# A change to a kernel

A Trainium2 kernel in Tile. Each change is traced through the code before it is run; then its result is given, and at the end why.

## The inputs

From the reference program:

~~~python
D_MODEL = 1024
BATCH = 1
SEQ = 512
DEPTH = 1
GRID_W = 64
CTX_LEN = 256
EPS = 1e-6
MLA_HEADS = 8
MLA_NOPE = 64
MLA_ROPE = 32
MLA_V_HEAD = 64
MLA_Q_LORA = 384
MLA_KV_LORA = 256
MLA_WIDTH = MLA_HEADS * MLA_V_HEAD
MLA_SCALE = (MLA_NOPE + MLA_ROPE) ** -0.5
ROPE_AXIS_DIM = MLA_ROPE // 2
ROPE_THETA = 10000.0
Q_BLOCK = 128
GLA_HEADS = 4
GLA_HEAD_K = 128
GLA_HEAD_V = 128
GLA_KEY = GLA_HEADS * GLA_HEAD_K
GLA_VALUE = GLA_HEADS * GLA_HEAD_V
GLA_QSCALE = GLA_HEAD_K ** -0.5
GATE_RANK = 16
GATE_NORM = 16.0
GLA_CHUNK = 64
D_FF = 2816
CONV_W = 3
IN_SPLITS = (MLA_Q_LORA, MLA_KV_LORA, MLA_ROPE, GLA_KEY, GLA_KEY, GLA_VALUE, GLA_VALUE, 2 * GATE_RANK, 2 * D_MODEL)
IN_COLS = sum(IN_SPLITS)
kernel_name = "hybrid_mla_gla_convglu_dit"
_drawn_inputs = setup_inputs
def setup_inputs(seed: int = 0) -> dict:
    key = jax.random.key(seed)
    ks = jax.random.split(key, 24)
    f32 = jnp.float32
    def normal(k, shape, s=1.0):
        return s * jax.random.normal(k, shape, f32)
    def dense(k, shape, fan_in, gain=1.0):
        return normal(k, shape, gain * fan_in ** -0.5)
    def norm_gain(k, shape):
        return 1.0 + normal(k, shape, 0.05)
    return {
        "x": normal(ks[0], (BATCH, SEQ, D_MODEL)),
        "c": normal(ks[1], (BATCH, D_MODEL)),
        "ctx": normal(ks[2], (BATCH, CTX_LEN, D_MODEL)),
        "c_ctx": normal(ks[3], (D_MODEL,)),
        "w_ada": dense(ks[4], (DEPTH, D_MODEL, 6 * D_MODEL), D_MODEL, 0.5),
        "b_ada": normal(ks[5], (DEPTH, 6 * D_MODEL), 0.01),
        "norm1_g": norm_gain(ks[6], (DEPTH, D_MODEL)),
        "w_in": dense(ks[7], (DEPTH, D_MODEL, IN_COLS), D_MODEL),
        "q_norm_g": norm_gain(ks[8], (DEPTH, MLA_Q_LORA)),
        "w_uq": dense(ks[9], (DEPTH, MLA_Q_LORA, MLA_HEADS * (MLA_NOPE + MLA_ROPE)), MLA_Q_LORA),
        "kv_norm_g": norm_gain(ks[10], (DEPTH, MLA_KV_LORA)),
        "w_ukv": dense(ks[11], (DEPTH, MLA_KV_LORA, MLA_HEADS * (MLA_NOPE + MLA_V_HEAD)), MLA_KV_LORA),
        "gla_w_decay": dense(ks[12], (DEPTH, 2, GATE_RANK, GLA_KEY), GATE_RANK),
        "gla_b_decay": normal(ks[13], (DEPTH, 2, GLA_KEY), 0.1),
        "gla_norm_g": norm_gain(ks[14], (DEPTH, GLA_HEAD_V)),
        "w_br_mla": dense(ks[15], (DEPTH, MLA_WIDTH, D_MODEL), MLA_WIDTH),
        "w_br_gla": dense(ks[16], (DEPTH, GLA_VALUE, D_MODEL), GLA_VALUE),
        "w_out": dense(ks[17], (DEPTH, D_MODEL, D_MODEL), D_MODEL),
        "norm2_g": norm_gain(ks[18], (DEPTH, D_MODEL)),
        "w_up": dense(ks[19], (DEPTH, D_MODEL, 2 * D_FF), D_MODEL),
        "conv_w": dense(ks[20], (DEPTH, CONV_W, CONV_W, D_FF), CONV_W * CONV_W),
        "conv_b": normal(ks[21], (DEPTH, D_FF), 0.01),
        "w_down": dense(ks[22], (DEPTH, D_FF, D_MODEL), D_FF),
        "final_g": norm_gain(ks[23], (D_MODEL,)),
    }
def setup_inputs(seed=0):
    import zlib
    import numpy as np
    out = dict(_drawn_inputs(seed))
    spreads = {}
    factors = {'ctx': 3.775,
     'c_ctx': 3.183,
     'b_ada': 5.415,
     'norm1_g': 4.866,
     'q_norm_g': 8.0,
     'w_uq': 4.111,
     'kv_norm_g': 8.0,
     'gla_w_decay': 3.211,
     'gla_b_decay': 8.0,
     'gla_norm_g': 8.0,
     'norm2_g': 3.533,
     'conv_b': 43.178}
    for name, (base, spread) in spreads.items():
        noise = np.random.default_rng([zlib.crc32(name.encode()), seed]).standard_normal(out[name].shape)
        drawn = base * np.exp(spread * noise) if base else spread * noise
        out[name] = jnp.asarray(drawn.astype(out[name].dtype))
    for name, factor in factors.items():
        out[name] = (out[name] * factor).astype(out[name].dtype)
    return out
~~~

## The kernel

This version passes the check below. Parts that the changes do not touch are left out, as marked.

~~~python
from contextlib import ExitStack
import numpy as np
import concourse.bass as bass
import concourse.tile as tile
from concourse import mybir
from concourse._compat import with_exitstack
F32 = mybir.dt.float32
F32R = mybir.dt.float32r
I32 = mybir.dt.int32
AF = mybir.ActivationFunctionType
ALU = mybir.AluOpType
AX = mybir.AxisListType
T = 512
C = 256
D = 1024
KT = 8
NH = 8
GH = 4
FF = 2816
NF = FF // 128
EPS = 1e-6
ATT_SCALE = 96.0 ** -0.5
GQ_SCALE = 128.0 ** -0.5
CQ, CKV, CKR, CGQ, CGK, CGV, CGR, CLOW, CGA, CGB = (
    0, 384, 640, 672, 1184, 1696, 2208, 2720, 2752, 3776)
ROWS = [("c", 8), ("c_ctx", 8), ("norm1_g", 8), ("b_ada", 48), ("q_norm_g", 3), ("kv_norm_g", 2),
# ... lines 27 to 32 left out
NROWS = _r
# ... lines 34 to 56 left out
NCONST = 128 * 2 + 64 + 4
@with_exitstack
def block_kernel(ctx: ExitStack, tc: tile.TileContext, p, out):
# ... lines 60 to 62 left out
        def __init__(self, name, eng):
            self.name, self.eng = name, eng
        def __getattr__(self, op):
            fn = getattr(self.eng, op)
            def call(*args, **kw):
                if self.name in behind:
                    with tc.issue_after(behind[self.name].ins):
                        return fn(*args, **kw)
                ins = fn(*args, **kw)
                return tc.keep_in_program_order(ins) if self.name in pinned else ins
            return call
    V, A, G, PE, SY = (Engine("V", nc.vector), Engine("A", nc.scalar), Engine("G", nc.gpsimd),
                       Engine("PE", nc.tensor), Engine("SY", nc.sync))
    cnt = [0]
    def tl(pool, shape, dt, tag, bufs=None):
        cnt[0] += 1
        kw = {} if bufs is None else {"bufs": bufs}
        return pool.tile(shape, dt, name=f"{tag}_{cnt[0]}", tag=tag, **kw)
    cpool = ctx.enter_context(tc.tile_pool(name="cpool", bufs=1))
    small = ctx.enter_context(tc.tile_pool(name="small", bufs=2))
    s4 = ctx.enter_context(tc.tile_pool(name="s4", bufs=30))
    st = ctx.enter_context(tc.tile_pool(name="st", bufs=4))
    psp = ctx.enter_context(tc.tile_pool(name="psp", bufs=4, space=bass.MemoryType.PSUM))
    A.preload_act_table_set("natural_log_exp_and_others")
    def pb():
        return tl(psp, [128, 512], F32, "pb", 4)
    def p2():
        return tl(psp, [128, 1024], F32, "p2", 2)
    def S4(shape, dt=F32R):
        return tl(s4, shape, dt, "s4")
    def S4f():
        return S4([128, 1024], F32)
    def sm(n, tag, bufs=2):
        return tl(small, [128, n], F32, tag, bufs)
    def raw_tile():
        return tl(st, [128, 1024], F32, "raw", 3)
    def whl():
        return tl(st, [128, 1024], F32R, "whi", 4), tl(st, [128, 1024], F32R, "wlo", 4)
    def f(ap):
        return ap.bitcast(F32)
    def tt(eng, out_, a, b, op):
        return eng.tensor_tensor(out=out_, in0=a, in1=b, op=op)
    def sub(eng, out_, a, b):
        eng.tensor_tensor(out=out_, in0=a, in1=b, op=ALU.subtract)
    def split(hi, lo, src, eng=None):
        A.copy(hi, src)
        sub(eng or G, lo, src, f(hi))
    def mm3(o, sh, sl, mh, ml, first, last):
        PE.matmul(o, lhsT=sh, rhs=mh, start=first, stop=False)
        PE.matmul(o, lhsT=sh, rhs=ml, start=False, stop=False)
        return PE.matmul(o, lhsT=sl, rhs=mh, start=False, stop=last)
    def mm(o, a, b, first=True, last=True):
        PE.matmul(o, lhsT=a, rhs=b, start=first, stop=last)
    def k3(t_, k, n):
        return t_[:, 0:k * n].rearrange("p (k n) -> p k n", k=k)
    def grp(ap, a):
        return ap.rearrange("p (a b) -> p a b", a=a)
    def rep(ap, a):
        return ap.rearrange("p (a b) -> p a b", a=1).broadcast_to([ap.shape[0], a, ap.shape[1]])
    def each(ap, n):
        return ap.rearrange("p (a b) -> p a b", b=1).broadcast_to([ap.shape[0], ap.shape[1], n])
    def rstd(ss, n, inv_n):
        v, r, t = sm(n, f"rv{n}"), sm(n, f"rr{n}"), sm(n, f"rt{n}")
        V.tensor_scalar(out=v, in0=ss, scalar1=inv_n, scalar2=EPS, op0=ALU.mult, op1=ALU.add)
        V.tensor_scalar(out=r.bitcast(I32), in0=v.bitcast(I32), scalar1=-0.5, scalar2=1597463007.0,
                        op0=ALU.mult, op1=ALU.add)
        V.tensor_scalar(out=v, in0=v, scalar1=-0.5, scalar2=None, op0=ALU.mult)
# ... lines 130 to 153 left out
    def view(name):
        return p[name][0].rearrange("(k p) n -> p k n", p=128)
# ... lines 156 to 159 left out
    def load_cols(w, c0, n=128, k0=0, k1=KT):
        r = raw_tile()
        load[0] = SY.dma_start(out=k3(r, k1 - k0, n), in_=w[:, k0:k1, c0:c0 + n])
        return r
    def split_w(r, n=1024, eng=None):
        h, l = whl()
        split(h[:, 0:n], l[:, 0:n], r[:, 0:n], eng)
        return h, l
# ... lines 168 to 181 left out
    def cols(name, j, n):
        return pcol[:, ROW0[name] + j:ROW0[name] + j + n]
    def col(name, j):
        return cols(name, j, 1)
    def mod_part(c0, acc, tile_):
        for k0 in (0, 4):
            r3 = k3(tile_(), 4, 256)
            SY.dma_start(out=r3, in_=w_ada[:, k0:k0 + 4, c0:c0 + 256])
            for k in range(4):
                c_ = csilu[:, k0 + k:k0 + k + 1]
                if k0 + k == 0:
                    V.tensor_scalar(out=acc, in0=r3[:, k, :], scalar1=c_, scalar2=None, op0=ALU.mult)
                else:
                    V.scalar_tensor_tensor(out=acc, in0=r3[:, k, :], scalar=c_, in1=acc, op0=ALU.mult, op1=ALU.add)
        return acc
    def mod_steps(c0, acc, tile_):
        r_ = [k3(tile_(), 4, 256) for _ in range(2)]
        for i in range(2):
            load[0] = SY.dma_start(out=r_[i], in_=w_ada[:, 4 * i:4 * i + 4, c0:c0 + 256])
        for k in range(KT):
            yield
            c_ = csilu[:, k:k + 1]
            if k == 0:
                V.tensor_scalar(out=acc, in0=r_[0][:, 0, :], scalar1=c_, scalar2=None, op0=ALU.mult)
            else:
                V.scalar_tensor_tensor(out=acc, in0=r_[k // 4][:, k % 4, :], scalar=c_, in1=acc, op0=ALU.mult,
                                       op1=ALU.add)
    def mod_small(acc, dst, add_cols, mul_cols):
        ps = pb()
        for i in range(2):
            mm(ps[:, i:i + 1], acc[:, i * 128:(i + 1) * 128], ones[:, 0:1])
        tt(V, dst, ps[:, 0:2], add_cols, ALU.add)
        if mul_cols is not None:
            tt(V, dst, dst, mul_cols, ALU.mult)
    def mod_fin(j, acc):
        j2 = 2 * (j % 4)
        if j < 4:
            mod_small(acc, modsh2[:, j2:j2 + 2], cols("b_ada", 24 + j2, 2), None)
        else:
            mod_small(acc, modsc2[:, j2:j2 + 2], b2sc[:, j2:j2 + 2], cols("norm2_g", j2, 2))
    def mp_tile():
        return sm(256, "mp", 2)
    def mod_bcast(acc, dst):
        ps = pb()
        mm(ps[:, 0:256], ones.broadcast_to([128, 128]), acc)
        tt(V, dst, dst, ps[:, 0:256], ALU.add)
    begun, ended = [], [0]
    def mod_begin(tile_, acc=None):
        begun.append(mod_part(3072 + len(begun) * 256, mp_tile() if acc is None else acc, tile_))
    def mod_end():
        j = ended[0]
        ended[0] += 1
        mod_fin(j, begun[j])
    hTh = [S4([128, 2, 512]) for _ in range(4)]
    hTl = [S4([128, 2, 512]) for _ in range(4)]
    cTh, cTl = [], []
    def lat(kt, a=0, n=512):
        return hTh[kt // 2][:, kt % 2, a:a + n], hTl[kt // 2][:, kt % 2, a:a + n]
    def cxt(kt, a=0, n=256):
        return cTh[kt // 4][:, kt % 4, a:a + n], cTl[kt // 4][:, kt % 4, a:a + n]
    def tok(kt, t):
        return lat(kt, t * 128, 128) if t < 4 else cxt(kt, (t - 4) * 128, 128)
    def proj(w, ps, tokens=lat, n=512):
        wh, wl = k3(w[0], 8, 128), k3(w[1], 8, 128)
        for k in range(KT):
            h_, l_ = tokens(k)
            mm3(ps[:, 0:n], wh[:, k, :], wl[:, k, :], h_, l_, k == 0, k == 7)
    LF = S4([128, 1024])
    lfs = LF[:, 0:768]
    WD = S4([128, 1024])
    wst, smask = WD[:, 0:512], f(WD)[:, 512:1024]
    oT = [None] * 4
    cstat2 = S4f()[:, 0:512]
    cstat = [grp(cstat2[:, 256 * i:256 * i + 256], KT) for i in range(2)]
    with tc.tile_pool(name="e1", bufs=1) as e1:
        def EK(n=768, dt=F32):
            return tl(e1, [128, n], dt, "kT", 4)
        def EP():
            return tl(e1, [128, 768], F32, "P", 4)
        qtab = tl(e1, [128, 512], F32, "qtab")
        X0 = tl(e1, [128, 512], F32, "X", 1)
        pk, pk2, pw = X0[:, 0:128], X0[:, 128:256], grp(X0[:, 256:512], 2)
        kcos, ksin = tl(e1, [128, 512], F32, "pl", 2), tl(e1, [128, 512], F32, "pl", 2)
        V.memset(cstat2, 0.0)
        V.memset(smask, 1.0)
        G.memset(f(wst), 0.0)
        def load_rows(eng, name, k):
            src = p[name]
            if name == "c_ctx":
                src = src.rearrange("(a b) -> a b", b=128)
            elif name == "gla_b_decay":
                src = src[0].rearrange("x (a b) -> (x a) b", b=128)
            else:
                src = src.rearrange("x (a b) -> (x a) b", b=128)
            r0 = ROW0[name]
            eng.dma_start(out=pk[r0:r0 + k, :] if r0 < NROW1 else pk2[r0 - NROW1:r0 - NROW1 + k, :], in_=src)
        ada, wraw, wj, xs, wq_raw, wkv_raw = {}, {}, {}, {}, [], []
        def load_ada(j):
            ada[j] = S4([128, 8, 128], F32), k3(raw_tile(), 8, 128)
            for i in range(2):
                SY.dma_start(out=ada[j][i], in_=w_ada[:, :, i * 1024 + j * 128:i * 1024 + j * 128 + 128])
        def load_w(j):
            wraw[j] = EK()
            SY.dma_start(out=wraw[j][:, 0:640], in_=w_in[:, j, CQ:CQ + 640])
        def load_x(t):
            xs[t] = S4([128, 1024], F32)
            src = p["x"][0, t * 128:(t + 1) * 128, :] if t < 4 else p["ctx"][0, (t - 4) * 128:(t - 3) * 128, :]
            SY.dma_start(out=xs[t], in_=src)
        def load_wq(k):
            wq_raw.append(EK())
            SY.dma_start(out=wq_raw[k], in_=w_uq[:, k, :])
        def load_wkv(k):
            wkv_raw.append(raw_tile())
            SY.dma_start(out=wkv_raw[k], in_=w_ukv[:, k, :])
        kvw = [[S4([128, 4, 256]) for _ in range(2)] for _ in range(2)]
        wpair = []
        def split_latents(j, parts=(0, 1)):
# ... lines 299 to 311 left out
        def split_wq(k):
            r3 = grp(wq_raw[k], 8)
            h_, l_ = whl()
            h3, l3 = grp(h_, 8), grp(l_, 8)
            for (a, b, c) in ((0, 96, 0), (96, 128, 64)):
                A.copy(h3[:, :, a:b], r3[:, :, c:c + b - a])
                sub(V, l3[:, :, a:b], r3[:, :, c:c + b - a], f(h3[:, :, a:b]))
            wqh.append(h3)
            wql.append(l3)
        wkv = {}
        def split_wkv(s, k):
            if k == 0:
                wkv[s] = (S4([128, 1024]), S4([128, 1024])) if s else whl()
            r4 = wkv_raw[k].rearrange("p (h s d) -> p h s d", h=8, s=2)[:, :, s, :]
            hv, lv = [grp(w[:, k * 512:(k + 1) * 512], 8) for w in wkv[s]]
            A.copy(hv, r4)
            sub(G, lv, r4, f(hv))
        def load_misc():
            src = k3(raw_tile(), 8, 128)
            SY.dma_start(out=src[:, :, 0:32], in_=w_in[:, :, CKR:CKR + 32])
            for x in range(2):
                SY.dma_start(out=src[:, :, 64 + 32 * x:80 + 32 * x], in_=w_in[:, :, CLOW + 16 * x:CLOW + 16 * x + 16])
            return src
        def split_misc(src):
            mh, ml_ = S4([128, 8, 128]), S4([128, 8, 128])
            sw_i = src[:, :, 0:32].rearrange("p k (a s d) -> p k a s d", a=2, s=2)
            sw_o = src[:, :, 32:64].rearrange("p k (a s d) -> p k a s d", a=2, s=2)
            lo_o = src[:, :, 64:128].rearrange("p k (x u d) -> p k x u d", x=2, u=2)
            for s in range(2):
                V.tensor_copy(sw_o[:, :, :, s, :], sw_i[:, :, :, 1 - s, :])
            V.tensor_copy(lo_o[:, :, :, 1, :], lo_o[:, :, :, 0, :])
            split(mh, ml_, src, V)
            return mh, ml_
        mr = []
        def misc_copy():
            mr.append(S4f())
            for d in range(2):
                A.copy(mr[0][64 * d:64 * d + 32, 0:512], mps[0][64 + 32 * d:96 + 32 * d, :])
        def misc_parts():
            for d in range(2):
                rw = slice(64 * d, 64 * d + 32)
                G.tensor_copy(lfs[rw, 0:512], mr[0][rw, 0:512])
                sub(G, lfs[64 * d + 32:64 * d + 64, 0:512], mr[0][rw, 0:512], f(lfs[rw, 0:512]))
        def decay_weights():
            r, wd2 = S4f(), S4([128, 2, 512])
            for d in range(2):
                SY.dma_start(out=r[64 * d:64 * d + 16, 0:512], in_=p["gla_w_decay"][0, d])
            for d in range(2):
                yield
                rw = slice(64 * d, 64 * d + 16)
                G.tensor_copy(wd2[rw, 0, :], r[rw, 0:512])
                yield
                sub(G, wd2[rw, 1, :], r[rw, 0:512], f(wd2[rw, 0, :]))
                for n in range(3):
                    SY.dma_start(out=f(wst)[64 * d + 16 * n:64 * d + 16 * n + 16, :], in_=f(wd2)[rw, n % 2, :])
        junk = tl(e1, [128, 1024], mybir.dt.bfloat16, "ph", 2)
        def squared(t0):
            ss = sm(2, "ssx2")
            for t in range(2):
                A.activation(junk, xs[t0 + t], AF.Square, accum_out=ss[:, t:t + 1])
            return ss
        def normalised(t, a, b):
            V.tensor_scalar(out=xs[t][:, a:b], in0=xs[t][:, a:b], scalar1=rx[t // 2][:, t % 2:t % 2 + 1], scalar2=None,
                            op0=ALU.mult)
        rx = [None, None, None]
        shc, scc = tl(small, [128, 8, 2], F32, "shc", 1), tl(small, [128, 8, 2], F32, "scc", 1)
        two, single = [p2(), p2()], [pb() for _ in range(4)]
        accK, accQ, accR, mp = *two, single[0], single[3]
        kb_ = [accK[:, 0:512], accK[:, 512:1024]]
        qb_ = [accQ[:, 0:512], accQ[:, 512:1024], accR]
        def modulation(j):
            for i in range(2):
                if j == 0 and i == 1:
                    fill(accK, 1, 128)
                for rnd in range(2):
                    for g in range(4):
                        kt = 2 * g + rnd
                        mm(mp[32 * g:32 * g + 32, 0:128], cstat[i][:, kt, :], ada[j][i][:, kt, :], (i, rnd) == (0, 0),
                           (i, rnd) == (1, 1))
            rows = EP()[:, 0:128]
            V.tensor_copy(rows, mp[:, 0:128])
            return rows
        def factors(j, rows):
            mm(mp[:, 0:4], rows, sel)
            V.tensor_scalar(out=shc[:, j, :], in0=mp[:, 0:2], scalar1=col("b_ada", j), scalar2=None, op0=ALU.add)
            V.tensor_scalar(out=scc[:, j, :], in0=mp[:, 2:4], scalar1=b1sc[:, j:j + 1], scalar2=col("norm1_g", j),
                            op0=ALU.add, op1=ALU.mult)
        tps = [0]
        def columns(j, ctx_, t0, n):
            tps[0] += not ctx_
            tp = (mp if j < 6 else single[2])[:, j % 2 * 256:j % 2 * 256 + 256] if ctx_ else single[1 + tps[0] % 2]
            for t in range(n):
                PE.transpose(tp[:, t * 128:(t + 1) * 128], xs[4 * ctx_ + t0 + t][:, j * 128:(j + 1) * 128], ident)
            return tp
        def modulated(j, ctx_, t0, n, tp):
            ht = EP()
            A.activation(ht[:, 0:128 * n], tp[:, 0:128 * n], AF.Identity, scale=scc[:, j, ctx_:ctx_ + 1],
                         bias=shc[:, j, ctx_:ctx_ + 1])
            h_, l_ = cxt(j) if ctx_ else lat(j, t0 * 128, n * 128)
            V.tensor_copy(h_, ht[:, 0:128 * n])
            sub(V, l_, ht[:, 0:128 * n], f(h_))
        def kv_w(j, k):
            return [kvw[j // 4][i][:, j % 4, k * 128:(k + 1) * 128] for i in range(2)]
        def kv_latents(j, a, b):
            h_, l_ = lat(j, a, b - a)
            for k in range(2):
                mm3(kb_[k][:, a:b], *kv_w(j, k), h_, l_, j == 0 and a == 0, j == 7)
        def q_latents(j, a, b, k0=0, k1=3):
            h_, l_ = lat(j, a, b - a)
            for k in range(k0, k1):
                ws = slice(k * 128, (k + 1) * 128)
                mm3(qb_[k][:, a:b], wj[j][0][:, ws], wj[j][1][:, ws], h_, l_, j == 0 and a == 0, j == 7)
        def fill(ps, n, width=256):
            for _ in range(n):
                mm(ps[:, 0:width], smask[:, 0:128], smask[:, 0:width])
        pinned |= {"PE", "V", "A", "G", "SY"}
        for name, k in ROWS[0:4]:
            load_rows(A, name, k)
        SY.dma_start(out=cst[:, 0:132], in_=p["consts"][:, 0:132])
        load_x(0)
        load_x(1)
        load_ada(0)
        load_w(0)
        load_x(2)
        load_x(3)
        load_ada(1)
        load_w(1)
        fill(accK, 3)
        fill(accK, 1, 128)
        ps_ = single[1]
        PE.transpose(ps_[:, 0:16], pk[0:16, :], ident[0:16, 0:16])
        fill(accK, 2)
        cc = pcol[:, 0:16]
        V.tensor_copy(cc, ps_[:, 0:16])
        se, sc_ = sm(16, "se", 1), sm(16, "sc_", 1)
        A.activation(se, cc, AF.Exp, scale=-1.0)
        V.tensor_scalar(out=se, in0=se, scalar1=1.0, scalar2=None, op0=ALU.add)
        V.reciprocal(sc_, se)
        tt(V, csilu, cc[:, 0:8], sc_[:, 0:8], ALU.mult)
        V.tensor_copy(cstat[0][:, :, 0], csilu)
        tt(V, cstat[0][:, :, 1], cc[:, 8:16], sc_[:, 8:16], ALU.mult)
        G.tensor_copy(cstat[1][:, :, 2:4], cstat[0][:, :, 0:2])
        ss = squared(0)
        PE.transpose(single[2][:, 0:NROW1], pk[0:NROW1, :], ident[0:NROW1, 0:NROW1])
        fill(accK, 1)
        V.tensor_copy(pcol[:, 16:NROW1], single[2][:, 16:NROW1])
        for dst, j in ((b1sc, 8), (b2sc, 32)):
# ... lines 459 to 493 left out
        def extra_loads(j):
# ... lines 495 to 501 left out
            elif j == 2:
# ... lines 503 to 505 left out
                load_x(5)
                SY.dma_start(out=cst[:, 132:NCONST], in_=p["consts"][:, 132:NCONST])
            elif j == 3:
                load_ada(6)
# ... lines 510 to 512 left out
            elif j == 4:
                for k in range(2):
                    load_wq(k)
                SY.dma_start(out=qtab, in_=p["consts"][:, NCONST:NCONST + 512])
                SY.dma_start(out=kcos[0:64, :], in_=p["consts"][0:64, NCONST + 512:NCONST + 1024])
                SY.dma_start(out=ksin[0:64, :], in_=p["consts"][64:128, NCONST + 512:NCONST + 1024])
                mraw_.append(load_misc())
                load_wq(2)
                for k in range(2):
                    load_wkv(k)
        def context(a, b):
            tp = [columns(kt, 1, 0, 2) for kt in range(a, b)]
            for kt in range(a, b):
                modulated(kt, 1, 0, 2, tp[kt - a])
        mraw_, ssc = [], sm(2, "ssx2")
        for j in range(1, 8):
# ... lines 529 to 563 left out
            elif j == 6:
                split_wq(0)
        pinned.discard("SY")
        def spread(ps, r_, n):
            for t in range(n):
                mm(ps[:, t * 128:(t + 1) * 128], r_[:, t:t + 1].broadcast_to([128, 128]), ident)
        def totals(ss, sq, n):
            for t in range(n):
                for i, s_ in enumerate(sq):
                    mm(ss[:, t:t + 1], s_[:, t * 128:(t + 1) * 128], ones[:, 0:1], i == 0, i == len(sq) - 1)
        def scaled(v, ss, width):
            V.tensor_scalar(out=v, in0=ss, scalar1=-0.5 / width, scalar2=-0.5 * EPS, op0=ALU.mult, op1=ALU.add)
        kvLh, kvLl, kvC = S4([128, 2, 512]), S4([128, 2, 512]), S4([128, 4, 256])
        def kvl(k, t=None):
            if t is None:
                return (kvLh[:, k, :], kvLl[:, k, :]), (kvC[:, k, :], kvC[:, 2 + k, :])
            if t < 4:
                return kvLh[:, k, t * 128:(t + 1) * 128], kvLl[:, k, t * 128:(t + 1) * 128]
            a = (t - 4) * 128
            return kvC[:, k, a:a + 128], kvC[:, 2 + k, a:a + 128]
        mps = [None, None]
        def misc(i, k0=0, k1=KT):
            tokens, n = ((lat, 512), (cxt, 256))[i]
            for k in range(k0, k1):
                h_, l_ = tokens(k)
                mm3(mps[i], mwh[:, k, :], mwl[:, k, :], h_, l_, k == 0, k == 7)
        def misc_out(i):
            n = (512, 256)[i]
            for d in range(2):
                src = mps[i][64 + 32 * d:96 + 32 * d, :]
                hi = lfs[64 * d:64 * d + 32, 512 * i:512 * i + n]
                A.copy(hi, src)
                sub(V, lfs[64 * d + 32:64 * d + 64, 512 * i:512 * i + n], src, f(hi))
        VV = [S4([128, 1024]) for _ in range(6)]
        kps, turn = [None], [1]
        def wide():
            turn[0] += 1
            return two[turn[0] % 2]
        def q_mm(h, qp):
            for k in range(3):
                mm3(qp, wqh[k][:, h, :], wql[k][:, h, :], qch[k], qcl[k], k == 0, k == 2)
        def q_table(qp):
            X = tl(e1, [128, 512], F32, "X", 1)
            tt(V, X, qp, qtab, ALU.mult)
            return X
        def q_parts(h, X):
            q2 = S4([128, 2, 512])
            A.copy(q2[:, 0, :], X)
            sub(G if h else V, q2[:, 1, :], X, f(q2[:, 0, :]))
            q2s[h] = q2
        def q_out(h, qp):
            q_parts(h, q_table(qp))
        def prep_q(h, qp):
            q_mm(h, qp)
            q_out(h, qp)
        def keys(pr):
            kp = wide()
            kps[0] = kp
            for (a, b, n) in ((0, 512, 0), (512, 768, 1)):
                for k in range(2):
                    ws = slice(k * 512 + pr * 128, k * 512 + (pr + 1) * 128)
                    mh, ml = kvl(k)[n]
                    mm3(kp[:, a:b], wkv[0][0][:, ws], wkv[0][1][:, ws], mh, ml, k == 0, k == 1)
        def key_parts(i):
            kp = kps[0][64 * i:64 * i + 64, 0:768]
            A.copy(kTh[i][0:64, :], kp)
            sub(V, kTl[i][0:64, :], kp, f(kTh[i][0:64, :]))
        def values(t, ps):
            for k in range(2):
                sh, sl = kvl(k, t)
                mm3(ps, sh, sl, *[w[:, k * 512:(k + 1) * 512] for w in wkv[1]], k == 0, k == 1)
        def values_out(t, ps):
            v4 = VV[t].rearrange("p (r b d) -> p r b d", r=4, b=4)
            p4 = ps.rearrange("p (r i d) -> p r i d", r=4, i=2)
            A.copy(v4[:, :, 0::3, :], p4)
            sub(V, v4[:, :, 1:3, :], p4, f(v4[:, :, 0::3, :]))
        q2s, P, open_, exped_ = {}, {h: [] for h in range(NH)}, [], []
        def scores(h, n):
            i, q2 = h % 2, q2s[h]
            cs = slice(n * 128, (n + 1) * 128)
            sp = wide()
            for (a, b) in ((0, 512), (512, 768)):
                mm3(sp[:, a:b], q2[:, 0, cs], q2[:, 1, cs], kTh[i][:, a:b], kTl[i][:, a:b], True, True)
            mx, rs = sm(1, "mx", 4), sm(1, "rs", 4)
            V.tensor_reduce(out=mx, in_=sp[:, 0:768], op=ALU.max, axis=AX.X, negate=True)
            pt = EP() if n < 2 else raw_tile()[:, 0:768]
            P[h].append(pt)
            open_.append((pt, rs, sp, mx))
        def exped():
            for pt, rs, sp, mx in open_:
                A.activation(pt, sp[:, 0:768], AF.Exp, bias=mx, accum_out=rs)
            exped_.extend(open_)
            open_.clear()
        def normed(n=4):
            for pt, rs, sp, mx in exped_[:n]:
                V.reciprocal(rs, rs)
                G.tensor_scalar(out=pt, in0=pt, scalar1=rs, scalar2=1.0, op0=ALU.mult, op1=ALU.mult)
            del exped_[:n]
        def heads_out(h, po):
            i, pr = h % 2, h // 2
            if i == 0:
                oT[pr] = S4([128, 2, 512])
            rw, ro = slice(64 * i, 64 * i + 64), slice(64 - 64 * i, 128 - 64 * i)
            hi, lo = oT[pr][rw, 0, :], oT[pr][rw, 1, :]
            A.copy(hi, po[rw, :])
            sub(V, lo, po[rw, :], f(hi))
            tt(V, lo, po[ro, :], f(lo), ALU.add)
        def turned(h, s):
            half, kk = divmod(s, 3)
            tp = single[s % 2]
            for m in range(2):
                for n in range(2):
                    PE.transpose(tp[:, m * 256 + n * 128:m * 256 + (n + 1) * 128],
                                 P[h][2 * half + n][:, (2 * kk + m) * 128:(2 * kk + m + 1) * 128], ident)
            ph, pl = tl(e1, [128, 512], F32R, "ph", 2), tl(e1, [128, 512], F32R, "pl", 2)
            A.copy(ph, tp)
            sub(V, pl, tp, f(ph))
            return ph, pl
        def weighed(h, s, po, x2_):
            half, kk = divmod(s, 3)
            vs = slice(h * 128, (h + 1) * 128)
            for m in range(2):
                kt = 2 * kk + m
                for x in x2_:
                    mm(po[:, half * 256:(half + 1) * 256], VV[kt][:, vs], x[:, m * 256:(m + 1) * 256],
                       kt == 0 and x is x2_[0], kt == 5 and x is x2_[1])
        glav, wv, gps, glv, m0 = [], [], {}, [None], []
        graw = []
        def gla_v_load(i):
            graw.append(S4f())
            SY.dma_start(out=k3(graw[i], 2, 512), in_=w_in[:, 2 * i:2 * i + 2, CGV:CGV + 512])
        def gla_v_split(k):
            if k % 2 == 0:
                whl_[:] = whl()
            wv.append([w[:, k % 2 * 512:k % 2 * 512 + 512] for w in whl_])
            split(*wv[k], graw[k // 2][:, k % 2 * 512:k % 2 * 512 + 512])
        whl_ = []
        def gla_v(t, k0=0, k1=KT):
            if k0 == 0:
                if t % 2 == 0:
                    glav.append(S4([128, 2, 512], F32))
                gps[t] = two[1 - t // 2][:, t % 2 * 512:t % 2 * 512 + 512] if t < 4 else pb()
            for k in range(k0, k1):
                sh, sl = tok(k, t)
                glv[0] = mm3(gps[t], sh, sl, *wv[k], k == 0, k == 7)
            if k1 == KT:
                A.copy(glav[t // 2][:, t % 2, :], gps[t])
        def between(h, s):
# ... lines 712 to 746 left out
            if (h, s) == (6, 5):
                begun.append(mp_tile())
                m0.append(mod_steps(3072, begun[0], raw_tile))
                next(m0[0])
                behind["SY"] = load[0]
            if h == 7:
                gla_v(*gla_fill[s])
                for _ in range(2 if s else 0):
                    next(m0[0], None)
        dw, X_ = decay_weights(), [None]
        gla_steps = [(4, 5), (5, 0), (5, 5), (6, 0), (6, 3), (6, 4), (6, 5), (7, 0)]
        gla_fill = [(0, 0, 2), (0, 2, 4), (0, 4, 6), (0, 6, 8), (1, 0, 4), (1, 4, 8)]
        cb_ = [single[1][:, 0:256], single[1][:, 256:512]]
        qA, qB, qC = S4([128, 2, 512]), S4([128, 2, 512]), S4([128, 2, 512])
        qch = [qA[:, 0, :], qA[:, 1, :], qC[:, 0, :]]
        qcl = [qB[:, 0, :], qB[:, 1, :], qC[:, 1, :]]
        sums = single[3]
        mps[0], mps[1] = single[2], sums[:, 0:256]
        vk = sm(4, "rv4")
        vq = sm(6, "rv6")
        def q_latent(k):
            g_ = col("q_norm_g", k)
            A.activation(qch[k], qb_[k], AF.Copy, scale=g_)
            V.scalar_tensor_tensor(out=qcl[k], in0=qb_[k], scalar=g_, in1=f(qch[k]), op0=ALU.mult, op1=ALU.subtract)
        def ctx_latents(a, b):
            for j in range(a, b):
                h_, l_ = cxt(j)
                mm3(cb_[0], *kv_w(j, 0), h_, l_, j == 0, False)
                mm3(cb_[1], *kv_w(j, 1), h_, l_, False, j == 7)
        sk, sq = [EK() for _ in range(2)], []
        for k in range(2):
            A.activation(sk[k][:, 0:512], kb_[k], AF.Square)
        q_latents(7, 0, 512)
        mwh, mwl = split_misc(mraw_[0])
        totals(sums, sk, 4)
        scaled(vk, sums[:, 0:4], 256)
        ctx_latents(0, 4)
        sq.append(EK())
        A.activation(sq[0][:, 0:512], qb_[0], AF.Square)
        rk = rstd_exp(None, 4, None, vk)
        spread(sums, rk, 4)
        split_wq(1)
        ctx_latents(4, 8)
        for k in (1, 2):
            sq.append(EK())
            A.activation(sq[k][:, 0:512], qb_[k], AF.Square)
            tt(V, sq[0][:, 0:512], sq[0][:, 0:512], sq[k][:, 0:512], ALU.add)
        q_latent(0)
        rb, kn = EP(), [EP(), EP()]
        A.copy(rb[:, 0:512], sums)
        for k in range(2):
            V.scalar_tensor_tensor(out=kn[k][:, 0:512], in0=kb_[k], scalar=col("kv_norm_g", k), in1=rb[:, 0:512],
                                   op0=ALU.mult, op1=ALU.mult)
            if k == 0:
                sc = EK()
                A.activation(sc[:, 0:512], single[1], AF.Square)
            A.copy(kvLh[:, k, :], kn[k][:, 0:512])
        for k in range(2):
            sub(V, kvLl[:, k, :], kn[k][:, 0:512], f(kvLh[:, k, :]))
        misc(0, 0, 3)
        q_latent(1)
        q_latent(2)
        totals(sums, sq[0:1], 4)
        totals(sums[:, 4:], [sc, sc[:, 256:]], 2)
        misc(0, 3, 8)
        scaled(vq[:, 0:4], sums[:, 0:4], 384)
        scaled(vq[:, 4:6], sums[:, 4:6], 256)
        rq = rstd_exp(None, 6, None, vq)
        split_wq(2)
        spread(sums, rq[:, 4:6], 2)
        spread(single[0], rq[:, 0:4], 4)
        A.copy(rb[:, 0:256], sums[:, 0:256])
        for s_ in (0, 1):
            for k in range(2):
                split_wkv(s_, k)
        q_mm(0, two[1][:, 0:512])
        rot, rot2, kc = EP(), EP(), kn[0]
        tt(V, rot[0:64, 0:512], mps[0][0:64, :], kcos[0:64, :], ALU.mult)
        for a in (0, 32):
            tt(V, rot2[32 - a:64 - a, 0:512], mps[0][a:a + 32, :], ksin[a:a + 32, :], ALU.mult)
        for k in range(2):
            V.scalar_tensor_tensor(out=kc[:, 256 * k:256 * k + 256], in0=cb_[k], scalar=col("kv_norm_g", k),
                                   in1=rb[:, 0:256], op0=ALU.mult, op1=ALU.mult)
        A.copy(kvC[:, 0:2, :], kc[:, 0:512].rearrange("p (k n) -> p k n", k=2))
        tt(V, qtab, qtab, single[0], ALU.mult)
        sub(V, kvC[:, 2:4, :], kc[:, 0:512].rearrange("p (k n) -> p k n", k=2), f(kvC[:, 0:2, :]))
        misc(1)
        q_out(0, two[1][:, 0:512])
        tt(V, rot[0:64, 0:512], rot[0:64, 0:512], rot2[0:64, 0:512], ALU.add)
        keys(0)
        A.copy(rot[0:64, 512:768], mps[1][0:64, :])
        kTh, kTl = [EK(768, F32R), EK(768, F32R)], [EK(768, F32R), EK(768, F32R)]
        A.copy(kTh[0][64:128, :], rot[0:64, :])
        sub(V, kTl[0][64:128, :], rot[0:64, :], f(kTh[0][64:128, :]))
        values(0, single[0])
        key_parts(0)
# ... lines 843 to 859 left out
        normed()
        values_out(2, single[1])
        exped()
        scores(0, 3)
        normed()
        values(3, single[2])
        step = turned(0, 0)
        exped()
        values_out(3, single[2])
        normed()
        pinned.discard("G")
        pend = None
        for h in range(NH):
            po = single[2 + h % 2]
            for s in range(6):
                next_ = turned(h + (s == 5), (s + 1) % 6) if (h, s) != (NH - 1, 5) else None
                between(h, s)
                weighed(h, s, po, step)
                step = next_
            pend = (h, po)
        pinned -= {"V", "A"}
        heads_out(*pend)
        gla_v(2)
    def sigmoid(dst, ps):
        A.activation(dst, ps, AF.Exp, scale=-1.0)
        A.activation(dst, dst, AF.Ln, bias=1.0)
        return A.activation(dst, dst, AF.Exp, scale=-1.0)
    yT = [None] * GH
    m1 = [None] * 4
    gt1 = S4([128, 1024], F32)
    G.dma_start(out=gt1, in_=p["b_ada"][0:1, 2048:3072].broadcast_to([128, 1024]))
    with tc.tile_pool(name="egl", bufs=1) as eg:
        pinned.add("G")
        G.memset(smask, 1.0)
        G.memset(grp(smask, 4)[:, :, 0:1], 0.0)
        pinned.discard("G")
        one_c = ones[:, 0:1].broadcast_to([128, 256])
        def E2(tag, n, bufs):
            return tl(eg, [128, 2, n], F32, tag, bufs)
        def w2():
            return tl(eg, [128, 512], F32, "w2", 2)
        def proj_kq(h):
            wk = split_w(load_cols(w_in, CGK + h * 128))
            kp = p2()
            proj(wk, kp)
            proj(wk, kp[:, 512:768], cxt, 256)
            gk = tl(eg, [128, 768], F32, "gk", 1)
            A.copy(gk, kp[:, 0:768])
            wq = split_w(load_cols(w_in, CGQ + h * 128))
            qp = pb()
            proj(wq, qp)
            gq = tl(eg, [128, 512], F32, "gq", 1)
            A.activation(gq, qp, AF.Copy, scale=GQ_SCALE)
            return gk, gq
        def decay(h):
            zp, zc = p2(), [pb(), pb()]
            T1, T2, C1, C2 = E2("T1", 512, 2), E2("T2", 512, 2), E2("C1", 256, 1), E2("C2", 256, 1)
            for d in range(2):
                rw = slice(64 * d, 64 * d + 64)
                wd = wst[rw, h * 128:(h + 1) * 128]
                mm(zp[:, d * 512:(d + 1) * 512], wd, lfs[rw, 0:512])
                mm(zc[d][:, 0:256], wd, lfs[rw, 512:768])
            z2 = (zp[:, 0:512], zp[:, 512:1024])
            c2 = (zc[0][:, 0:256], zc[1][:, 0:256])
            for t1, t2, z in ((T1, T2, z2), (C1, C2, c2)):
                for d in range(2):
                    bd = col("gla_b_decay", 4 * d + h)
                    A.activation(t1[:, d, :], z[d], AF.Abs, bias=bd)
                    V.tensor_scalar(out=t2[:, d, :], in0=z[d], scalar1=bd, scalar2=0.0, op0=ALU.add, op1=ALU.min)
                A.activation(t1, t1, AF.Exp, scale=-1.0)
                A.activation(t1, t1, AF.Ln, bias=1.0)
                sub(V, t2, t2, t1)
            for t1, t2, m in ((T1, T2, smask), (C1, C2, one_c)):
                V.tensor_tensor_scan(out=t1[:, 0, :], data0=m, data1=t2[:, 0, :], initial=0.0, op0=ALU.mult, op1=ALU.add)
                V.tensor_tensor_scan(out=t1[:, 1, :][:, ::-1], data0=m, data1=t2[:, 1, :][:, ::-1], initial=0.0,
                                     op0=ALU.mult, op1=ALU.add)
            ml = tl(small, [128, 3, 8], F32, "ml", 2)
            for d, (mi, la, tot) in enumerate(((63, 127, 255), (64, 0, 0))):
                B4 = grp(T1[:, d, :], 4)
                V.tensor_copy(ml[:, 0, 4 * d:4 * d + 4], B4[:, :, mi])
                V.tensor_copy(ml[:, 1, 4 * d:4 * d + 4], B4[:, :, la])
                sub(V, grp(T2[:, d, :], 4), B4, B4[:, :, mi:mi + 1].broadcast_to([128, 4, 128]))
                V.tensor_scalar(out=C2[:, d, :], in0=C1[:, d, :], scalar1=C1[:, d, tot:tot + 1], scalar2=-1.0,
                                op0=ALU.subtract, op1=ALU.mult)
            sub(V, ml[:, 2, :], ml[:, 1, :], ml[:, 0, :])
            A.activation(ml, ml, AF.Exp, scale=1.0 / 16)
            A.activation(T1, T2, AF.Exp, scale=1.0 / 16)
            A.activation(T2, T2, AF.Exp, scale=-1.0 / 16)
            A.activation(C1, C2, AF.Exp, scale=1.0 / 16)
            return T1, T2, C1, C2, ml
        def g8(t_):
            return t_.rearrange("p d (a b) -> p (d a) b", a=4)
        def apply(kq, dec):
            gk, gq = kq
            T1, T2, C1, C2, ml = dec
            Qp, Qi = S4([128, 2, 512], F32), S4([128, 2, 512], F32)
            tt(G, C1, rep(gk[:, 512:768], 2), C1, ALU.mult)
            tt(V, T2, rep(gk[:, 0:512], 2), T2, ALU.mult)
            tt(V, g8(Qi), g8(T2), each(ml[:, 2, :], 128), ALU.mult)
            tt(V, Qp, rep(gq, 2), T1, ALU.mult)
            return Qp, Qi
        ORDER = ([0, 1, 2, 3], [3, 2, 1, 0])
        def vh(h, t):
            return glav[t // 2][:, t % 2, h * 128:(h + 1) * 128]
# ... lines 964 to 977 left out
        def states(h, dec):
# ... lines 979 to 981 left out
            for d in range(2):
                for t in range(2):
                    mm(up[:, d * 512:d * 512 + 128], C2[:, d, t * 128:(t + 1) * 128], vh(h, 4 + t), t == 0, t == 1)
                for n in range(3):
                    t = ORDER[d][n]
                    mm(up[:, d * 512 + (n + 1) * 128:d * 512 + (n + 2) * 128], T1[:, d, t * 128:(t + 1) * 128], vh(h, t))
            for d in range(2):
                A.copy(St[:, d, ORDER[d][0], :], up[:, d * 512:d * 512 + 128])
# ... lines 990 to 996 left out
        def output(h, dec, Q, St):
            K = dec[1]
            Qp, Qi = Q
            xy = grp(p2(), 4)
            lo_, hi_ = slice(0, 64), slice(64, 128)
            for t in range(4):
                xt = xy[:, t, :]
                c0, c1 = slice(t * 128, t * 128 + 64), slice(t * 128 + 64, t * 128 + 128)
                cs = slice(t * 128, t * 128 + 128)
                mm(grp(xt[hi_, :], 2)[:, :, lo_], K[:, 1, c1], Qp[:, 1, cs])
                mm(xt[lo_, 64:192], K[:, 0, c0], Qp[:, 0, cs])
                mm(xt[hi_, 64:128], K[:, 0, c1], Qp[:, 0, c1])
                mm(xt[lo_, 0:64], K[:, 1, c0], Qp[:, 1, c0])
            Am = w2()
            tt(V, Am.rearrange("p (t b n) -> p t b n", t=4, b=2),
               xy.rearrange("p t (b u n) -> p t b u n", b=2, u=2)[:, :, :, 0, :],
               twice_diag.rearrange("p (t b n) -> p t b n", t=1, b=2).broadcast_to([128, 4, 2, 64]), ALU.mult)
            for hf in range(2):
                rw = slice(64 * hf, 64 * hf + 64)
                V.copy_predicated(grp(Am, 4)[rw, :, rw], below.bitcast(I32).rearrange("p (a b) -> p a b", a=1)[rw]
                                  .broadcast_to([64, 4, 64]), xy[rw, :, 64:128])
            op = pb()
            for t in range(4):
                cs = slice(t * 128, (t + 1) * 128)
                mm(op[:, cs], Qi[:, 0, cs], St[:, 0, t, :], True, False)
                mm(op[:, cs], Qi[:, 1, cs], St[:, 1, t, :], False, False)
                mm(op[:, cs], Am[:, cs], vh(h, t), False, True)
            on = w2()
            A.activation(on, op, AF.Square)
# ... lines 1026 to 1030 left out
        def gate(h):
            wr = split_w(load_cols(w_in, CGR + h * 128))
            rp = pb()
            proj(wr, rp)
            gr = tl(eg, [128, 512], F32, "gr", 1)
            sigmoid(gr, rp)
            tt(V, gr, rp, gr, ALU.mult)
            return gr
        def gate_out(h, on, gr):
            tp = pb()
            for t in range(4):
                cs = slice(t * 128, (t + 1) * 128)
                PE.transpose(tp[:, cs], on[:, cs], ident)
            V.scalar_tensor_tensor(out=gr, in0=tp, scalar=col("gla_norm_g", 0), in1=gr, op0=ALU.mult, op1=ALU.mult)
            yT[h] = S4([128, 2, 512])
            split(yT[h][:, 0, :], yT[h][:, 1, :], gr, V)
# ... lines 1047 to 1061 left out
        for t in range(3, 6):
            gla_v(t)
            if t > 3:
                mod_begin(S4f)
                mod_end()
        pinned.clear()
        behind["PE"] = glv[0]
        kq = proj_kq(0)
        Q = apply(kq, dec)
        gr = gate(0)
        to_tokens(dec, Q)
        for h in range(GH):
# ... lines 1074 to 1080 left out
            else:
                merge_mla(2 * h)
                mod_end()
                mod_begin(S4f)
                merge_mla(2 * h + 1)
            gate_out(h, on, gr)
            if h + 1 < GH:
                Q = apply(kq, dec)
                gr = gate(h + 1)
                to_tokens(dec, Q)
                mod_begin(S4f)
                merge_mla(2 * h + 1)
    behind.clear()
    emf = ctx.enter_context(tc.tile_pool(name="emf", bufs=1))
    x2 = [tl(emf, [128, 1024], F32, f"x2{t}") for t in range(4)]
    for t in range(4):
        SY.dma_start(out=x2[t], in_=p["x"][0, t * 128:(t + 1) * 128, :])
    mg = [None] * 8
    wo = []
    def load_wo(k, tile_=raw_tile):
        r = tile_()
        SY.dma_start(out=r, in_=w_out[:, k, :])
        h_, l_ = S4([128, 1024]), S4([128, 1024])
        split(h_, l_, r, V if k in (5, 7) else G)
        wo.append((h_, l_))
    def up_weights(i):
        return split_w(load_cols(w_up, FF + i * 128)), split_w(load_cols(w_up, i * 128))
    def up_mm(w, ps, a, b):
        for w_, p_ in zip(w, ps):
            wh, wl = k3(w_[0], 8, 128), k3(w_[1], 8, 128)
            for k in range(KT):
                mm3(p_[:, a:b], wh[:, k, :], wl[:, k, :], h2h[k // 2][:, k % 2, a:b], h2l[k // 2][:, k % 2, a:b],
                    k == 0, k == 7)
    with tc.tile_pool(name="emg", bufs=1) as em_:
        def merge_weights(j):
            return (split_w(load_cols(w_in, CGB + j * 128)), split_w(load_cols(w_brg, j * 128, k1=4), 512))
        def mraw():
            return tl(em_, [128, 1024], F32, "xn", 3)
        gsum = p2()
        ahead = merge_weights(0)
        for j in range(8):
# ... lines 1122 to 1150 left out
            elif j == 7:
                with tc.issue_after(bg_.ins):
                    mod_fin(7, m_)
                    gp = p2()
                    for half in range(2):
                        hs = slice(half * 512, (half + 1) * 512)
                        mm(gp[:, hs], ones.broadcast_to([128, 128]), gm[:, hs])
                        tt(V, gt1[:, hs], gt1[:, hs], gp[:, hs], ALU.add)
        for k in range(4, 8):
# ... lines 1160 to 1162 left out
        def w_out_norm(t):
            cs = slice(t * 128, (t + 1) * 128)
            mp = p2()
            for k in range(8):
                for half in range(2):
                    hs = slice(half * 512, (half + 1) * 512)
                    mm3(mp[:, hs], mg[k][:, 0, cs], mg[k][:, 1, cs], wo[k][0][:, hs], wo[k][1][:, hs], k == 0, k == 7)
            xn = mraw()
            for half in range(2):
                hs = slice(half * 512, (half + 1) * 512)
                tt(V, xn[:, hs], mp[:, hs], gt1[:, hs], ALU.mult)
                tt(V, x2[t][:, hs], x2[t][:, hs], xn[:, hs], ALU.add)
# ... lines 1175 to 1179 left out
        def transposed(t, xn):
            cs = slice(t * 128, (t + 1) * 128)
            for kk in range(2):
                tp = pb()
# ... lines 1184 to 1215 left out
    with tc.tile_pool(name="eff", bufs=1) as ef:
# ... lines 1217 to 1220 left out
        hid, gelu = [], []
        def up_out(i, ps):
            gp, vp = ps
            ac = tl(ef, [128, 512], F32, "ac", 2)
            def cw(dy, dx):
                n = ((dy + 1) * 3 + dx + 1) * NF + i
                return cwT[:, n:n + 1]
# ... lines 1228 to 1245 left out
        for i in range(3, NF):
            w = up_weights(i)
            if i in (4, 8, 12, 16):
                part = mod_part(5120 + (i - 4) * 64, mp_tile(), raw_tile)
            ps = (pb(), pb())
            up_mm(w, ps, 0, 512)
            up_out(i, ps)
            if i in (5, 9, 13, 17):
                mod_bcast(part, gt2[:, (i - 5) * 64:(i - 1) * 64])
# ... lines 1255 to 1261 left out
        def down(k, t, half, w, a=0, n=512):
            cs, hs = slice(t * 128, (t + 1) * 128), slice(half * 512 + a, half * 512 + a + n)
            mm3(acc[t][half][:, a:a + n], hid[k][:, 0, cs], hid[k][:, 1, cs], w[0][:, hs], w[1][:, hs], k == 0,
                k == NF - 1)
        def load_down(k):
            r = raw_tile()
            SY.dma_start(out=r, in_=w_down[:, k, :])
            tt(V, r, r, gt2, ALU.mult)
            return r
        NL = 4
# ... lines 1272 to 1274 left out
        for k in range(NF - NL):
# ... lines 1276 to 1280 left out
            for t in range(4):
                for half in range(2):
                    down(k, t, half, w)
        def residual(t, a, b, ps):
            tt(V, x2[t][:, a:b], x2[t][:, a:b], ps, ALU.add)
        for t in range(4):
            last = t == 3
# ... lines 1288 to 1294 left out
            for i, (a, b) in enumerate(parts):
# ... lines 1296 to 1306 left out
                else:
                    cs = slice(t * 128, (t + 1) * 128)
                    rest = pb()[:, 0:256]
                    for n in range(NL):
# ... lines 1311 to 1329 left out
            for i in range(2):
                hs = slice(512 * i, 512 * i + 512)
                if last and i == 1:
                    V.scalar_tensor_tensor(out=x2[t][:, hs], in0=x2[t][:, hs], scalar=r2, in1=fg[:, hs], op0=ALU.mult,
# ... lines 1334 to 1336 left out
                else:
                    A.activation(x2[t][:, hs], x2[t][:, hs], AF.Copy, scale=r2)
                (A if last and i == 0 else SY).dma_start(out=out[0, t * 128:(t + 1) * 128, hs], in_=x2[t][:, hs])
TC_KW = {"schedule_with_timeline_sim": True}
_INS = ["x", "c", "ctx", "c_ctx", "w_ada", "b_ada", "norm1_g", "w_in", "q_norm_g", "w_uq", "kv_norm_g", "w_ukv",
        "gla_w_decay", "gla_b_decay", "gla_norm_g", "w_br_mla", "w_br_gla", "w_out", "norm2_g", "w_up", "conv_w",
        "conv_b", "w_down", "final_g"]
def kernel(**inputs):
# ... lines 1345 to 1348 left out
    for name in _INS + ["consts"]:
        a = _constants() if name == "consts" else np.ascontiguousarray(inputs[name])
        arrays[f"in_{name}_dram"] = a
        args[name] = nc.dram_tensor(f"in_{name}_dram", a.shape, mybir.dt.from_np(a.dtype), kind="ExternalInput").ap()
    out = nc.dram_tensor("out_0_dram", (1, T, D), F32, kind="ExternalOutput").ap()
# ... lines 1354 to 1358 left out
~~~

## The check

Each version is built for the chip and then run in the instruction-level simulator with its race detector on. The run must end, and the outputs must be finite and agree with the reference within bounds. A version can fail by a data race, a semaphore race, a deadlock, NaN or inf, wrong values, a read of memory that it has not written, or a refusal by the build. The simulator fills memory that was never written with NaN and refuses most reads of bytes that still belong to an earlier tile. Tile gives a tile its slot at its first write; tiles of one tag take their slots in the order in which the code first writes them, while other ready work may be reordered; a deadlock over slots is found when the kernel is built.

## Change 1, to the kernel above

~~~diff
--- before.py
+++ after.py
@@ -248,10 +248,10 @@
             mm3(ps[:, 0:n], wh[:, k, :], wl[:, k, :], h_, l_, k == 0, k == 7)
     LF = S4([128, 1024])
     lfs = LF[:, 0:768]
-    WD = S4([128, 1024])
-    wst, smask = WD[:, 0:512], f(WD)[:, 512:1024]
+    wst = S4([128, 1024])
     oT = [None] * 4
-    cstat2 = S4f()[:, 0:512]
+    masks = S4f()
+    cstat2, filler = masks[:, 0:512], masks[:, 512:1024]
     cstat = [grp(cstat2[:, 256 * i:256 * i + 256], KT) for i in range(2)]
     with tc.tile_pool(name="e1", bufs=1) as e1:
         def EK(n=768, dt=F32):
@@ -263,7 +263,7 @@
         pk, pk2, pw = X0[:, 0:128], X0[:, 128:256], grp(X0[:, 256:512], 2)
         kcos, ksin = tl(e1, [128, 512], F32, "pl", 2), tl(e1, [128, 512], F32, "pl", 2)
         V.memset(cstat2, 0.0)
-        V.memset(smask, 1.0)
+        V.memset(filler, 1.0)
         G.memset(f(wst), 0.0)
         def load_rows(eng, name, k):
             src = p[name]
@@ -363,7 +363,8 @@
                 yield
                 sub(G, wd2[rw, 1, :], r[rw, 0:512], f(wd2[rw, 0, :]))
                 for n in range(3):
-                    SY.dma_start(out=f(wst)[64 * d + 16 * n:64 * d + 16 * n + 16, :], in_=f(wd2)[rw, n % 2, :])
+                    SY.dma_start(out=f(wst)[64 * d + 16 * n:64 * d + 16 * n + 16, 512 * d:512 * d + 512],
+                                 in_=f(wd2)[rw, n % 2, :])
         junk = tl(e1, [128, 1024], mybir.dt.bfloat16, "ph", 2)
         def squared(t0):
             ss = sm(2, "ssx2")
@@ -423,7 +424,7 @@
                 mm3(qb_[k][:, a:b], wj[j][0][:, ws], wj[j][1][:, ws], h_, l_, j == 0 and a == 0, j == 7)
         def fill(ps, n, width=256):
             for _ in range(n):
-                mm(ps[:, 0:width], smask[:, 0:128], smask[:, 0:width])
+                mm(ps[:, 0:width], filler[:, 0:128], filler[:, 0:width])
         pinned |= {"PE", "V", "A", "G", "SY"}
         for name, k in ROWS[0:4]:
             load_rows(A, name, k)
@@ -776,9 +777,10 @@
         sk, sq = [EK() for _ in range(2)], []
         for k in range(2):
             A.activation(sk[k][:, 0:512], kb_[k], AF.Square)
+        tt(V, sk[0][:, 0:512], sk[0][:, 0:512], sk[1][:, 0:512], ALU.add)
         q_latents(7, 0, 512)
         mwh, mwl = split_misc(mraw_[0])
-        totals(sums, sk, 4)
+        totals(sums, sk[0:1], 4)
         scaled(vk, sums[:, 0:4], 256)
         ctx_latents(0, 4)
         sq.append(EK())
@@ -805,9 +807,10 @@
             sub(V, kvLl[:, k, :], kn[k][:, 0:512], f(kvLh[:, k, :]))
         misc(0, 0, 3)
         q_latent(1)
+        tt(V, sc[:, 0:256], sc[:, 0:256], sc[:, 256:512], ALU.add)
         q_latent(2)
         totals(sums, sq[0:1], 4)
-        totals(sums[:, 4:], [sc, sc[:, 256:]], 2)
+        totals(sums[:, 4:], [sc], 2)
         misc(0, 3, 8)
         scaled(vq[:, 0:4], sums[:, 0:4], 384)
         scaled(vq[:, 4:6], sums[:, 4:6], 256)
@@ -889,6 +892,7 @@
     gt1 = S4([128, 1024], F32)
     G.dma_start(out=gt1, in_=p["b_ada"][0:1, 2048:3072].broadcast_to([128, 1024]))
     with tc.tile_pool(name="egl", bufs=1) as eg:
+        smask = LF[:, 768:1024].bitcast(mybir.dt.bfloat16)
         pinned.add("G")
         G.memset(smask, 1.0)
         G.memset(grp(smask, 4)[:, :, 0:1], 0.0)
@@ -915,10 +919,9 @@
             zp, zc = p2(), [pb(), pb()]
             T1, T2, C1, C2 = E2("T1", 512, 2), E2("T2", 512, 2), E2("C1", 256, 1), E2("C2", 256, 1)
             for d in range(2):
-                rw = slice(64 * d, 64 * d + 64)
-                wd = wst[rw, h * 128:(h + 1) * 128]
-                mm(zp[:, d * 512:(d + 1) * 512], wd, lfs[rw, 0:512])
-                mm(zc[d][:, 0:256], wd, lfs[rw, 512:768])
+                wd = wst[:, d * 512 + h * 128:d * 512 + (h + 1) * 128]
+                mm(zp[:, d * 512:(d + 1) * 512], wd, lfs[:, 0:512])
+                mm(zc[d][:, 0:256], wd, lfs[:, 512:768])
             z2 = (zp[:, 0:512], zp[:, 512:1024])
             c2 = (zc[0][:, 0:256], zc[1][:, 0:256])
             for t1, t2, z in ((T1, T2, z2), (C1, C2, c2)):
~~~

### Trace

1. The hunks in diff order.
 - `WD` becomes `wst`, a full [128,1024] F32R tile. `smask` leaves it. `masks = S4f()` carries `cstat2` in columns 0:512 and `filler` in 512:1024. All use tag s4.
 - The V memset of `smask` becomes one of `filler`. The G memset of `f(wst)` now covers 1024 columns.
 - The decay-weight DMAs go to columns 512d:512d+512.
 - `fill` reads `filler`.
 - V adds `sk[1]` into `sk[0]`, and `totals` gets `sk[0:1]`.
 - V adds `sc[:, 256:512]` into `sc[:, 0:256]`, and `totals` gets `[sc]`.
 - `smask` becomes `LF[:, 768:1024]` read as bf16.
 - `decay` contracts over 128 partitions instead of 64.

2. Slots of s4. Before: `LF`, `WD`, one `S4f`. After: `LF`, `wst`, `masks`. That is three tiles of 4096 bytes either way. First writes keep their order: `V.memset(cstat2)` opens the masks tile, then `G.memset(f(wst))` opens the other. Does `masks` live longer than the old cstat tile? It is held until the last `fill` or the last `modulation`, whichever is later. The printed fills are in the startup and in `modulation(0)`, while `cstat` serves later `modulation(j)` calls. Printed lines therefore give no longer hold. Whether an unseen line, for instance in 529 to 563 or in `between`, calls `fill` late cannot be seen.

3. Fill operands. `filler[:, 0:128]` and `filler[:, 0:256]` are F32 in SBUF, as the old `f(WD)` view was. The writer is `V.memset(filler, 1.0)` over all 512 columns, before `fill(accK, 3)`. `cstat2` is memset separately, and its later writes touch columns 0:512 only. No bytes are shared.

4. Who writes `wst`? The memset zeroes rows 0..127, columns 0..1023. For d=0, n=0,1,2 the DMAs write rows 0:16, 16:32, 32:48, columns 0:512. For d=1 they write rows 64:80, 80:96, 96:112, columns 512:1024. The source `f(wd2)[rw, n % 2, :]` is [16,512] and so is the destination. The memset-to-DMA overwrite is a tracked dependency on one tile. The remaining bytes stay zero: rows 48:64 and 64:128 for columns 0:512, rows 0:64 and 112:128 for columns 512:1024.

5. Does the wider contraction give the same sum? For d=0, h=3, `wd = wst[:, 384:512]`; rows 64..127 there are zero. For d=1, h=0, `wst[:, 512:640]` has zero in rows 0..63. So the other direction contributes value times zero. This is harmless only if those `lfs` rows are finite and written. `misc_parts` writes rows 0:32, 32:64, 64:96 and 96:128 of columns 0:512 over d=0,1. `misc_out(1)` has slices 512:768 for the same four row groups. The old pair d=0, d=1 read all 128 rows too, so nothing new is read. Its call is among lines not printed, but the old reads required the same writes.

6. Split terms. `split_misc` duplicates the 16 low-rank columns, so rows 64d..64d+31 hold hi twice, and rows +32..+63 hold lo twice. The weights are hi at n=0, lo at n=1, hi at n=2, and zero in the last 16 rows: hi·hi, hi·lo, lo·hi, as before.

7. PSUM for `decay`. `zp[:, 0:512]` and `zp[:, 512:1024]` are separate banks. `zc[0]` and `zc[1]` are separate `pb` tiles. Each output is one matmul with first and last set, 512 or 256 columns, so no group is left open. Both operands are F32R with 128 partitions starting at 0.

8. `sk`. A writes `sk[0]` and `sk[1]`, columns 0:512, from `kb_`. V then adds elementwise in place; input and output are the same addresses at the same pace, with two SBUF inputs both from partition 0. The cross-engine wait comes from the tracked write. `totals(sums, sk[0:1], 4)` runs for t=0..3 with i=0 and `len(sq)-1`=0, so start and stop are both true. The value is the sum of (k0²+k1²) over partitions, equal to the former two-step accumulation apart from rounding.

9. Could the V add form a slot cycle under pinning? It needs the A squares, which need `kb_` from the already issued latents. Tag kT has four slots: `wq_raw[1]`, `wq_raw[2]`, `sk[0]`, `sk[1]`, since `split_wq(0)` has released one. `sq[0]` is written after `totals` in the code and needs one slot. `sk[1]` is now released at the V add, earlier than before, and `sk[0]` after the totals. `sq[1]` can take a further released slot. Nothing in V ahead of the add waits on `sq`. No cycle.

10. `sc`. A squares all of `single[1]`: context latent 0 in 0:256, latent 1 in 256:512. V adds the halves before `totals(sums[:, 4:], [sc], 2)`, whose t=0,1 reads 0:128 and 128:256. The ranges of the add are disjoint inputs with the output on the first. `sums[:, 4:]` uses start on the bank that holds columns 0:4. The Trainium skill's PSUM page says that `first_mm` clears bits, not data, and columns 0:4 are complete by then, so they survive.

11. `smask`. 256 F32R elements are 1024 bytes, which is 512 bf16 elements; `grp(smask, 4)` is [128,4,128]. Does anything own these bytes? `lfs` ends at column 768, byte 3072, and `smask` starts there. G writes 1.0 and then 0.0 at elements 0, 128, 256, 384, all in SBUF, before the scans in `decay`. Same-tile overlap orders the two memsets and the scans. Could an earlier `smask` reader exist in `e1`? The only printed uses were `fill` and the memset, both renamed.

12. Scan operand type. `data0=m` is now bf16 beside an fp32 `data1` and fp32 output. The skill's VectorE page gives fp32 internal compute, with stream elements converted. 0 and 1 are exact in bf16, and the accumulated output remains fp32, so a low-precision accumulation check has no narrow output to refuse. Both `[::-1]` views are on fp32 tiles. The skill does not say that a scan accepts mixed stream types, nor how the builder treats the width-changing `bitcast`; the slice is contiguous and of whole words.

13. Lifetime of `LF`. The last `decay` reads both `lfs` and `smask`, so the slot is held to the same point as before. The `wst` slot is also held until then, as `WD` was.

14. Forecast. The riskiest new accesses are the bf16 mask inside `LF`, closed by `lfs = LF[:, 0:768]` and the two G memsets, and the 128-row contraction, closed by `G.memset(f(wst), 0.0)` with DMAs confined to columns 512d. The arithmetic is preserved and no unordered pair shows. The residual risk is a builder refusal of the width-changing view or the mixed-type scan, and a late unseen `fill`. A pass is expected.

Verdict before the run: it passes the check (chance of passing: 86 in 100).

### Result

The version passed the check.

## Why change 1 passed

A near version deadlocked:

~~~text
DeadlockException: Deadlock detected!
Tile s4_224_1344 (needed by I-1345, InstTensorCopy from kernel.py::71) is waiting for a slot of tag 's4' of pool 's4' (bufs=30); all of that tag's slots are held by s4_10_81, s4_11_82, s4_127_746, s4_128_747, s4_129_748, s4_12_83, s4_130_749, s4_131_750, s4_132_751, s4_133_752, s4_134_753, s4_135_754, s4_136_755, s4_137_756, s4_138_757, s4_13_84, s4_14_85, s4_15_86, s4_16_87, s4_172_1035, s4_17_88, s4_18_89, s4_19_90, s4_20_91, s4_214_1290, s4_217_1307, s4_96_500, s4_97_501, s4_98_502, s4_99_503.
If the tiles on a line above must be live at the same time, raise bufs= for their tag or give some of them another tag.
[cut]
~~~

From that version to this one:

~~~diff
--- before.py
+++ after.py
@@ -252,5 +252,5 @@
     oT = [None] * 4
     masks = S4f()
-    cstat2, smask = masks[:, 0:512], masks[:, 512:1024]
+    cstat2, filler = masks[:, 0:512], masks[:, 512:1024]
     cstat = [grp(cstat2[:, 256 * i:256 * i + 256], KT) for i in range(2)]
     with tc.tile_pool(name="e1", bufs=1) as e1:
@@ -264,5 +264,5 @@
         kcos, ksin = tl(e1, [128, 512], F32, "pl", 2), tl(e1, [128, 512], F32, "pl", 2)
         V.memset(cstat2, 0.0)
-        V.memset(smask, 1.0)
+        V.memset(filler, 1.0)
         G.memset(f(wst), 0.0)
         def load_rows(eng, name, k):
@@ -425,5 +425,5 @@
         def fill(ps, n, width=256):
             for _ in range(n):
-                mm(ps[:, 0:width], smask[:, 0:128], smask[:, 0:width])
+                mm(ps[:, 0:width], filler[:, 0:128], filler[:, 0:width])
         pinned |= {"PE", "V", "A", "G", "SY"}
         for name, k in ROWS[0:4]:
@@ -893,4 +893,5 @@
     G.dma_start(out=gt1, in_=p["b_ada"][0:1, 2048:3072].broadcast_to([128, 1024]))
     with tc.tile_pool(name="egl", bufs=1) as eg:
+        smask = LF[:, 768:1024].bitcast(mybir.dt.bfloat16)
         pinned.add("G")
         G.memset(smask, 1.0)
~~~

The version holds because the change adds no long-lived tile to tag `s4`, which has bufs=30. In the kernel before the change, `LF` and `WD` lived until the last `decay`, with `smask` sharing `WD` beside `wst`, and the `cstat2` tile could be released early. Now `wst` fills a whole tile, so the mask needs another home. `smask = LF[:, 768:1024].bitcast(mybir.dt.bfloat16)` puts it in 1024 bytes of `LF` that `lfs = LF[:, 0:768]` leaves free: 512 elements, exact for 0 and 1. `filler` and `cstat2` are the only views of `masks`, so its slot returns after the last `fill` and the last `modulation`.

The near version kept `smask` in `masks[:, 512:1024]`. The `G.memset(smask, 1.0)` and the scans in `egl` then held that tile, making three long-lived tiles instead of two. Its message lists 30 holders. The eleven consecutive names `s4_10` to `s4_20` match `hTh` (4), `hTl` (4), `LF`, `wst` and `masks`, so `s4_20_91` is likely `masks`, the slot that `s4_224_1344` lacked. The message places I-1345 at `kernel.py::71`, which is the wrapper line `ins = fn(*args, **kw)`, so the call that needed the slot is not shown.

The rule, that a slot stays held until its tile's last accessor, is how Tile releases a tile; the message itself shows only which tiles held the slots. The wider contraction is safe because `G.memset(f(wst), 0.0)` leaves zero weights for the other direction's rows.

The trace in hindsight. The forecast was right. Steps 2, 11 and 13 carry the decisive matter, but none counts long-lived `s4` tiles: two before, three in the near version, two now.

Step 13 is false: "the slot is held to the same point as before" and "The wst slot is also held until then, as WD was". `LF` was last read by the `decay` matmuls and now lasts to the later scan on `smask`; `wst` now ends at the matmuls, while `WD` lasted to the scan. The two ends change places and the count stays two.

Step 2 rested on unseen lines for a late `fill`, and step 5 on the unprinted calls that write `lfs`. The result settles these doubts, the bitcast and the mixed-type scan for the build and simulator; a chip run is not run.

To carry over. When a shared tile is split or a view moves to another tile, follow every view to its last accessor and count the tiles of the tag that stay live together, since one late accessor of a small corner holds the whole slot.
